# A change to a kernel

A Trainium2 kernel in raw Bass. Each change is traced through the code before it is run; then its result is given, and at the end why.

## The inputs

From the reference program:

~~~python
D_MODEL = 1024
BATCH = 1
SEQ = 512
DEPTH = 1
DEC_BATCH = 1
DEC_SEQ = 512
PAST_LEN = 128
GRID_W = 64
HEAD_DIM = 64
N_Q_HEADS = 8
N_KV_HEADS = 2
Q_GROUP = N_Q_HEADS // N_KV_HEADS
ATTN_W = N_Q_HEADS * HEAD_DIM
KV_W = N_KV_HEADS * HEAD_DIM
LRU_W = D_MODEL - ATTN_W
LRU_BLOCKS = 8
LRU_BLOCK_DIM = LRU_W // LRU_BLOCKS
CONV_W = 4
LRU_C = 8.0
N_EXPERTS = 16
EXPERT_CAPACITY_FACTOR = 2
D_EXPERT = D_MODEL
Q_BLOCK = 128
ROPE_THETA = 10000.0
EPS = 1e-6
IN_W = ATTN_W + 2 * KV_W + 2 * LRU_W
kernel_name = "hybrid_gqa_rglru_ec_moe_encoder"
_drawn_inputs = setup_inputs
def setup_inputs(seed: int = 0) -> dict:
    key = jax.random.key(seed)
    ks = jax.random.split(key, 20)
    f32 = jnp.float32
    nrm = lambda k, shape, s: jax.random.normal(k, shape, f32) * s
    u = jax.random.uniform(ks[12], (DEPTH, 2, LRU_W), f32, minval=0.9, maxval=0.999)
    a_base = u ** (1.0 / LRU_C)
    lam = jnp.log(a_base) - jnp.log1p(-a_base)
    return {
        "x_prompt": nrm(ks[0], (BATCH, SEQ, D_MODEL), 1.0),
        "x_sample": nrm(ks[1], (DEC_BATCH, DEC_SEQ, D_MODEL), 1.0),
        "norm1_g": 1.0 + nrm(ks[2], (DEPTH, D_MODEL), 0.02),
        "w_in": nrm(ks[3], (DEPTH, D_MODEL, IN_W), D_MODEL ** -0.5),
        "q_norm_g": 1.0 + nrm(ks[4], (DEPTH, HEAD_DIM), 0.02),
        "k_norm_g": 1.0 + nrm(ks[5], (DEPTH, HEAD_DIM), 0.02),
        "conv_w": nrm(ks[6], (DEPTH, CONV_W, LRU_W), CONV_W ** -0.5),
        "conv_b": nrm(ks[7], (DEPTH, LRU_W), 0.02),
        "lru_w_r": nrm(ks[8], (DEPTH, 2, LRU_BLOCKS, LRU_BLOCK_DIM, LRU_BLOCK_DIM), LRU_BLOCK_DIM ** -0.5),
        "lru_b_r": nrm(ks[9], (DEPTH, 2, LRU_W), 0.02),
        "lru_w_i": nrm(ks[10], (DEPTH, 2, LRU_BLOCKS, LRU_BLOCK_DIM, LRU_BLOCK_DIM), LRU_BLOCK_DIM ** -0.5),
        "lru_b_i": nrm(ks[11], (DEPTH, 2, LRU_W), 0.02),
        "lru_lambda": lam,
        "w_out": nrm(ks[13], (DEPTH, D_MODEL, D_MODEL), D_MODEL ** -0.5),
        "norm2_g": 1.0 + nrm(ks[14], (DEPTH, D_MODEL), 0.02),
        "router_w": nrm(ks[15], (DEPTH, D_MODEL, N_EXPERTS), D_MODEL ** -0.5),
        "exp_w_gate": nrm(ks[16], (DEPTH, N_EXPERTS, D_MODEL, D_EXPERT), D_MODEL ** -0.5),
        "exp_w_up": nrm(ks[17], (DEPTH, N_EXPERTS, D_MODEL, D_EXPERT), D_MODEL ** -0.5),
        "exp_w_down": nrm(ks[18], (DEPTH, N_EXPERTS, D_EXPERT, D_MODEL), D_EXPERT ** -0.5),
    }
def setup_inputs(seed=0):
    import zlib
    import numpy as np
    out = dict(_drawn_inputs(seed))
    spreads = {}
    factors = {'norm1_g': 3.412,
     'q_norm_g': 8.0,
     'k_norm_g': 8.0,
     'lru_b_r': 8.0,
     'lru_b_i': 7.82,
     'norm2_g': 3.828}
    for name, (base, spread) in spreads.items():
        noise = np.random.default_rng([zlib.crc32(name.encode()), seed]).standard_normal(out[name].shape)
        drawn = base * np.exp(spread * noise) if base else spread * noise
        out[name] = __import__('jax').numpy.asarray(drawn.astype(out[name].dtype))
    for name, factor in factors.items():
        out[name] = (out[name] * factor).astype(out[name].dtype)
    return out
~~~

## The kernel

This version passes the check below. Parts that the changes do not touch are left out, as marked.

~~~python
from contextlib import ExitStack
import concourse.bass as bass
from concourse import mybir
F32 = mybir.dt.float32
F32R = mybir.dt.float32r
U32 = mybir.dt.uint32
ALU = mybir.AluOpType
ACT = mybir.ActivationFunctionType
AX_X = mybir.AxisListType.X
P = 128
SEQS = 2
GRID_W = 64
ROPE_THETA = 10000.0
EPS = 1e-6
LRU_C = 8.0
CONV_LEFT = 2
def layer_program(nc, x0, x1, norm1_g, w_in, q_norm_g, k_norm_g, conv_w, conv_b, lru_w_r, lru_b_r,
                  lru_w_i, lru_b_i, lru_lambda, w_out, norm2_g, router_w, w_gate, w_up, w_down,
                  rope_cos, rope_sin, y):
    S, D = x0.shape[1], x0.shape[2]
    T = SEQS * S
    NB = T // P
    BPS = S // P
    KC = D // P
    HD = q_norm_g.shape[1]
    LRU_W = lru_lambda.shape[2]
    CT = LRU_W // P
    ATTN_W = D - LRU_W
    HQ = ATTN_W // HD
# ... lines 30 to 34 left out
    E = router_w.shape[2]
    CAP = 2 * S // E
    assert SEQS * CAP == P and HD * 2 == P
    h2_rows = nc.dram_tensor("h2_rows", (T, D), F32, kind="Internal").ap()
    GW = 256
    XR0, GATE0 = QKV, QKV + LRU_W
    GROUPS = [("xr", 0, XR0), ("xr", 2, XR0 + GW), ("qkv", 2 * GW, 2 * GW), ("qkv", 0, 0), ("qkv", GW, GW),
# ... lines 42 to 46 left out
    sem = lambda name: ctx.enter_context(nc.semaphore(name))
    base = -(-nc.sbuf_base // 64) * 64
    K = 1024
    def at(name, offset, shape, dt):
# ... lines 51 to 58 stand in the diff
    root1 = small[:, 16:24]
# ... lines 60 to 66 stand in the diff
    hT_hi = at("hT_hi", R1, [P, KC, T], F32R)
    hT_lo = at("hT_lo", R1 + 32 * K, [P, KC, T], F32R)
    w_raw = at("w_raw", R1 + 64 * K, [P, KC, GW], F32)
    w_hi = at("w_hi", R1 + 72 * K, [P, 2, KC, GW], F32R)
    w_lo = at("w_lo", R1 + 88 * K, [P, 2, KC, GW], F32R)
    XP = S + TAPS - 1
# ... lines 73 to 82 left out
    mult = [at(f"mult{d}", R3 + (16 + 16 * d) * K, [P, T], F32) for d in range(2)]
# ... lines 84 to 97 left out
    NH = HQ + KVH
# ... lines 99 to 114 left out
    pairs = [R6 + 12 * K + 6 * K * i for i in range(BPS)] + [R1 + 120 * K + 512]
    q_pair = [at(f"q_pair{i}", o, [P, HQ, 2, HD], F32) for i, o in enumerate(pairs)]
    k_pair = [at(f"k_pair{i}", o + 4 * K, [P, KVH, 2, 2, HD], F32) for i, o in enumerate(pairs)]
# ... lines 118 to 130 stand in the diff
        R1 + 64 * K + 8 * K * k for k in range(2)]
    wo_hi = [at(f"wo_hi{k}", o, [P, D], F32R) for k, o in enumerate(wo_at)]
    wo_lo = [at(f"wo_lo{k}", o + 4 * K, [P, D], F32R) for k, o in enumerate(wo_at)]
    wo_raw = [at(f"wo_raw{k}", o + 4 * K, [P, D], F32) for k, o in enumerate(wo_at)]
# ... lines 135 to 144 stand in the diff
    RAW0 -= RAW0 % 64
    raw_gate = at("raw_gate", RAW0, [P, 4, 2, D], F32)
    raw_down = at("raw_down", R1 + 64 * K, [P, 4, 2, D], F32)
    raw_up = at("raw_up", R1 + 96 * K, [P, 4, 2, D], F32)
    SPLIT = 6
    e_hi = at("e_hi", R1 + 8 * K, [P, SPLIT, D], F32R)
    e_lo = at("e_lo", R1 + 32 * K, [P, SPLIT, D], F32R)
    xs = at("xs", R1 + 56 * K, [P, 2, D], F32)
    xsT_hi = at("xsT_hi", SM, [P, 2, KC, P], F32R)
    xsT_lo = at("xsT_lo", SM + 8 * K, [P, 2, KC, P], F32R)
    silu = at("silu", SM + 16 * K, [P, D], F32)
    hid = at("hid", SM + 20 * K, [P, D], F32)
    hidT_hi = at("hidT_hi", SM + 24 * K, [P, KC, P], F32R)
# ... lines 158 to 164 stand in the diff
    g1_loaded, vec_loaded = sem("g1_loaded"), sem("vec_loaded")
    pool_ready, ident_zeroed = sem("pool_ready"), sem("ident_zeroed")
# ... lines 167 to 171 left out
    vec_t, vec_copied = sem("vec_t"), sem("vec_copied")
# ... lines 173 to 185 left out
    scores_done, max_done, exp_done, recip_done, prob_done = (
        sem("scores_done"), sem("max_done"), sem("exp_done"), sem("recip_done"), sem("prob_done"))
    probT_done, probT_hi_done, probT_lo_done = sem("probT_done"), sem("probT_hi_done"), sem("probT_lo_done")
    pv_done, mixA_hi_done, mixA_lo_done = sem("pv_done"), sem("mixA_hi_done"), sem("mixA_lo_done")
    consts3_loaded, mixL_hi_done, mixL_lo_done = sem("consts3_loaded"), sem("mixL_hi_done"), sem("mixL_lo_done")
    wo_loaded = [sem(f"wo_loaded{k}") for k in range(KC)]
    wo_hi_done, wo_lo_done = sem("wo_hi_done"), sem("wo_lo_done")
    xa_loaded = sem("xa_loaded")
    outproj_done, x2_done, sumsq2_done, root2_done, h2_done = (
# ... lines 195 to 204 stand in the diff
    row_hi, row_lo, row_used = sem("row_hi"), sem("row_lo"), sem("row_used")
    idx_copied, xs_loaded, xsT_done, xsT_hi_done, xsT_lo_done = (
        sem("idx_copied"), [sem(f"xs_loaded{i}") for i in range(2)], sem("xsT_done"), sem("xsT_hi_done"), sem("xsT_lo_done"))
# ... lines 208 to 214 left out
        before = sum(GROUPS[i][0] == kind for i in range(g))
# ... lines 216 to 226 left out
    LRU_AT = {}
# ... lines 228 to 256 left out
        first = [step for step in LRU_AT.get(n, []) if step[0] == "scan"]
# ... lines 258 to 266 left out
    HEADS = SEQS * HQ
    UNITS = HEADS * BPS
# ... lines 269 to 274 left out
        first = 3 + 7 * i
# ... lines 276 to 280 left out
    WO_EARLY = 6
# ... lines 282 to 301 left out
    def pair_cols(head):
        kv = head % HQ // (HQ // KVH)
        first = 2 * HD * kv + (HD if head % 2 == 0 else 0)
        return slice(first, first + 2 * HD)
    def v_of(v):
# ... lines 307 to 318 stand in the diff
                    for n in range(P // BD):
                        sp.dma_start(bd_raw[n * BD:(n + 1) * BD, 2 * d + m, n * BD:(n + 1) * BD],
# ... lines 321 to 359 left out
        sp.dma_start(g2b[:, :], norm2_g[0:1, :].to_broadcast([P, D])).then_inc(consts3_loaded, 16)
        sp.dma_start(router[:, :, :], router_w[0].rearrange("(k p) e -> p k e", p=P)).then_inc(consts3_loaded, 16)
        sp.wait_ge(pv_done, UNITS)
        def load(raw, i, w, e, loaded):
            sp.dma_start(raw[:, i, :, :], w[0, e, 2 * i * P:2 * (i + 1) * P, :].rearrange("(r p) n -> p r n", p=P)
                         if isinstance(e, int) else
# ... lines 366 to 372 stand in the diff
                    load(raw_gate, i, w_gate, 0, gate_loaded)
            if b:
                c = b - 1
# ... lines 376 to 394 stand in the diff
        def step_loads(e, first=False):
            for i in range(4):
                if first and i == 2:
                    for p in range(2):
                        sp.wait_ge(xs_loaded[p], 16)
# ... lines 400 to 414 left out
    def _(pool):
# ... lines 416 to 462 left out
        for kind, n in attn:
            if kind == "split_lo" and n >= 2 * WO_EARLY:
                i, cols = (n - 2 * WO_EARLY) // 2, slice(n % 2 * S, (n % 2 + 1) * S)
                pool.wait_ge(mixL_hi_done, n - 2 * WO_EARLY + 1)
                pool.tensor_tensor(mixL_lo[:, i, cols], lru_out[:, i, cols], mixL_hi[:, i, cols].bitcast(F32), ALU.subtract).then_inc(mixL_lo_done, 1)
            elif kind == "slot" and 0 <= n - 1 < UNITS:
                u = n - 1
# ... lines 470 to 482 stand in the diff
        for e in range(4):
# ... lines 484 to 493 stand in the diff
            pool.wait_ge(ys_done, e + 2)
            pool.sem_inc(scatter_ready, 1)
            pool.indirect_dma_start(y, bass.IndirectOffsetOnAxis(ap=idx_now[:, 2:3], axis=0), ys[:, :], None, compute_op=ALU.add).then_inc(scattered, 16)
            pool.wait_ge(scattered, e * 16 + 16)
            pool.sem_inc(ys_free, 1)
        pool.sem_inc(ys_free, 1)
        with pool.Fori(0, (E - 4) // 2) as pair:
            e = pair * 2
# ... lines 502 to 514 stand in the diff
            if kind == "square":
                if n == 0:
# ... lines 517 to 520 left out
                act.activation(qk_sq[:, n % 2, :], qkv[:, n, 0:QK], ACT.Square).then_inc(qk_sq_done, 1)
# ... lines 522 to 524 left out
            elif kind == "hi":
# ... lines 526 to 530 left out
                for copy in range(2):
                    ins = act.activation(k_pair[i][:, :, 0, copy, :].bitcast(F32R),
# ... lines 533 to 616 left out
        for kind, n in attn:
# ... lines 618 to 636 left out
            elif kind == "slot":
# ... lines 638 to 649 left out
                if u < UNITS:
                    if u == 0:
                        act.wait_ge(gated, SEQS * CT)
                    act.wait_ge(max_done, u + 1)
                    if u >= PROB_SLOTS:
                        act.wait_ge(probT_done, BPS * ((u - PROB_SLOTS) // BPS + 1))
                    act.activation(prob[:, u % PROB_SLOTS, :], bank[:, u % 2, :], ACT.Exp, bias=row_stat[:, 0, u:u + 1],
                                   accum_out=row_stat[:, 1, u:u + 1]).then_inc(exp_done, 1)
# ... lines 658 to 684 stand in the diff
            if isinstance(row, int) and 16 <= row < 19:
                act.wait_ge(row_used, row - 11)
            elif not isinstance(row, int) or row >= SPLIT:
                act.wait_ge(row_used, first + back if back >= 0 else first - -back)
            act.activation(e_hi[:, (8 * m + j) % SPLIT, :], raw[:, j // 2, j % 2, :], ACT.Copy).then_inc(row_hi, inc)
        def turn_hi(out, done, count, out_done):
# ... lines 691 to 696 left out
        def results(e):
            act.wait_ge(ys_free, e + 1)
            act.activation(ys[:, :], bank[:, 4:6, :].rearrange("p a b -> p (a b)"), ACT.Copy,
                           scale=gate_all[:, e:e + 1] if isinstance(e, int) else gate_all[:, bass.ds(e, 1)]).then_inc(ys_done, 1)
        def step_hi(e, parity):
# ... lines 702 to 705 left out
            for j in range(8):
                hi_row(n, 1, raw_down, down_loaded, (e + 1) * 16, j)
                if j == 5:
                    act.wait_ge(hid_done, e + 1)
# ... lines 710 to 718 stand in the diff
        turn_hi(xsT_hi[:, 1, :, :], xsT_done, 2, xsT_hi_done)
        for j in range(8):
# ... lines 721 to 745 left out
    def _(pe):
# ... lines 747 to 751 left out
        for step in steps:
            kind, arg = step[0], step[1:]
            if kind == "normalise":
# ... lines 755 to 760 left out
                for h in range(2):
                    for k in range(4):
                        ins = pe.transpose(bank[:, 4 + 2 * (b % 2) + h, k * P:(k + 1) * P],
# ... lines 764 to 771 stand in the diff
                what, c0, _ = GROUPS[g]
                if g == 0 and j % 2 == 0:
# ... lines 774 to 779 left out
                if what == "qkv":
                    for i in range(2):
                        tok = slice((2 * j + i) * P, (2 * j + i + 1) * P)
                        for k in range(KC):
                            ins = product(bank[:, j, i * GW:(i + 1) * GW], hT_hi[:, k, tok], hT_lo[:, k, tok],
                                          wh[:, k, :], wl[:, k, :], k == 0, k == KC - 1)
                else:
                    ch = slice((j % 2) * P, (j % 2 + 1) * P)
                    tok = slice((j // 2) * S, (j // 2 + 1) * S)
                    for k in range(KC):
                        ins = product(bank[:, j, :], wh[:, k, ch], wl[:, k, ch], hT_hi[:, k, tok], hT_lo[:, k, tok],
                                      k == 0, k == KC - 1)
                ins.then_inc(proj_done, 1)
            elif kind == "gates":
# ... lines 794 to 798 left out
                for m in range(2):
                    for s in range(SEQS):
                        tok = slice(s * S, (s + 1) * S)
                        ins = product(bank[:, 4 + 2 * m + s, :], bd_hi[:, 2 * d + m, :], bd_lo[:, 2 * d + m, :],
                                      xc_hi[:, tok], xc_lo[ct][:, tok], True, True)
                ins.then_inc(gates_done, 1)
        def transposes(out_bank, pieces, done):
# ... lines 806 to 812 stand in the diff
                if k < ATTN_W // P:
                    pe.wait_ge(mixA_lo_done, k + 1)
# ... lines 815 to 821 stand in the diff
            return ins
        for kind, n in attn:
# ... lines 824 to 836 left out
            elif kind == "slot":
# ... lines 838 to 854 left out
                if 0 <= v < UNITS:
                    head, kc = divmod(v, BPS)
                    pair, s = head // 2, head // HQ
                    if kc == 0 and head % 2 == 0 and pair:
                        pe.wait_ge(mixA_lo_done, pair if pair < PAIRS_ONE_BANK else pair - 1)
                    pe.wait_ge(v_lo_done, 1)
                    pe.wait_ge(v_zeroed, 2)
                    pe.wait_ge(probT_lo_done, v + 1)
# ... lines 863 to 905 stand in the diff
                    cols = slice(h * 512, (h + 1) * 512)
                    ins = product(bank[:, first_bank + h, :], l_hi[:, j, :], l_lo[:, j, :], e_hi[:, slot, cols], e_lo[:, slot, cols],
                                  j == 0, j == 7)
                ins.then_inc(row_used, inc_last if j == 7 else 1)
        def turn_tokens(loaded, parity):
            pe.wait_ge(xs_loaded[parity], loaded)
            for h in range(2):
                transposes(6 + h, [xs[:, parity, (4 * h + i) * P:(4 * h + i + 1) * P] for i in range(4)], xsT_done)
        def turn_hidden(e):
            pe.wait_ge(hid_done, e + 1)
            for h in range(2):
# ... lines 917 to 923 stand in the diff
        rows(0, 2, 2, xsT_hi[:, 0, :, :], xsT_lo[:, 0, :, :], {})
        def step_pe(e, parity, more):
            n = (e + 1) * 24
            other = 1 - parity
            def hidden():
                pe.wait_ge(xsT_lo_done, e * 2 + 4)
# ... lines 930 to 951 left out
    def _(dve):
        own = [0]
        def link(ins):
            own[0] += 1
            ins.then_inc(dve_step, 1)
            dve.wait_ge(dve_step, own[0])
# ... lines 958 to 1006 left out
        for step in steps:
            kind, arg = step[0], step[1:]
            if kind == "normalise":
# ... lines 1010 to 1019 left out
                if b < NB:
# ... lines 1021 to 1025 left out
                    dve.scalar_tensor_tensor(out=x_norm[:, b % 2, :], in0=x_nat[:, b, :], scalar=rstd1[:, b:b + 1],
                                             in1=g1b[:, :], op0=ALU.mult, op1=ALU.mult).then_inc(xn_ready, 1)
                if b and b != BPS:
                    empty_turned(b - 1)
            elif kind == "w_lo":
                g, = arg
                dve.wait_ge(whi_done, g + 1)
                dve.tensor_tensor(w_lo[:, g % 2, :, :], w_raw[:, :, :], w_hi[:, g % 2, :, :].bitcast(F32),
# ... lines 1034 to 1040 stand in the diff
                link(dve.tensor_scalar(sp_neg, lam, -1.0, None, ALU.mult))
                dve.tensor_tensor(sp_abs, lam, sp_neg, ALU.max).then_inc(sp_abs_done, 1)
                dve.tensor_scalar(sp_pos, sp_neg, 0.0, None, ALU.max)
                dve.wait_ge(sp_exp_done, 1)
                link(dve.tensor_scalar(sp_den, sp_exp, 2.0, None, ALU.add))
# ... lines 1046 to 1106 left out
        for kind, n in attn:
# ... lines 1108 to 1115 left out
            elif kind == "slot":
# ... lines 1117 to 1126 left out
                if 0 <= u - 1 < UNITS:
                    dve.wait_ge(exp_done, u)
                    dve.reciprocal(row_stat[:, 2, u - 1:u], row_stat[:, 1, u - 1:u]).then_inc(recip_done, 1)
                if 0 <= t < UNITS:
                    dve.wait_ge(probT_hi_done, t + 1)
                    dve.tensor_tensor(probT_lo[:, t % BPS, :], bank[:, 2 + t % BPS, :], probT_hi[:, t % BPS, :].bitcast(F32),
                                      ALU.subtract).then_inc(probT_lo_done, 1)
# ... lines 1134 to 1186 stand in the diff
            dve.wait_ge(row_hi, first + (8 * m + j + 1))
            dve.tensor_tensor(e_lo[:, slot, :], raw[:, j // 2, j % 2, :], e_hi[:, slot, :].bitcast(F32), ALU.subtract).then_inc(row_lo, inc)
        def turn_lo(out, hi, hi_done, count, done):
            for h in range(2):
                dve.wait_ge(hi_done, count + (h + 1))
                dve.tensor_tensor(out[:, 4 * h:4 * h + 4, :], bank[:, 6 + h, :].rearrange("p (k t) -> p k t", k=4),
                                  hi[:, 4 * h:4 * h + 4, :].bitcast(F32), ALU.subtract).then_inc(done, 1)
# ... lines 1194 to 1247 left out
    S, D = inputs["x_prompt"].shape[1:]
# ... lines 1249 to 1257 left out
~~~

## The check

Each version is built for the chip and then run in the instruction-level simulator with its race detector on. The run must end, and the outputs must be finite and agree with the reference within bounds. A version can fail by a data race, a semaphore race, a deadlock, NaN or inf, wrong values, a read of memory that it has not written, or a refusal by the build. The simulator fills memory that was never written with NaN and refuses most reads of bytes that still belong to an earlier tile. The race detector takes semaphore waits and drains, with what follows from them, as order. Queue order serves between TensorE's matmuls and transposes, except in the row-tile case below; on another engine it does not order a compute instruction's write after an earlier compute instruction's read, whatever the distance. It also counts as data races, when nothing orders them, two engines on one PSUM bank and 32-partition quadrant, reads included; two matmuls from different row tiles of one tiling mode into one bank and quadrant; and two Pool instructions in which different Q7 cores both read or both write the same 16 partitions, the cores being counted from each operand's start partition. A wait on an engine's compute instruction covers its earlier compute instructions. Most reads of SBUF or PSUM bytes last written under another tensor's name are refused, padding included.

## Change 1, to the kernel above

~~~diff
--- before.py
+++ after.py
@@ -51,8 +51,9 @@
         return nc.alloc_sbuf_tensor_at(name, shape, dt, offset=base + offset)
     ident = at("ident", 0, [P, P], F32)
     small = at("small", 512, [P, 256], F32)
-    vec_rows = at("vec_rows", 1536, [44, P], F32)
-    vecs = at("vecs", 2048, [P, 44], F32)
+    VECS = 44 + D // P
+    vec_rows = at("vec_rows", 1536, [VECS, P], F32)
+    vecs = at("vecs", 2048, [P, VECS], F32)
     SM = 2560
     eps = small[:, 0:1]
     sumsq1 = small[:, 8:16]
@@ -60,7 +61,7 @@
     rstd1 = small[:, 24:32]
     sp_neg, sp_abs, sp_exp, sp_den, sp_z, sp_z2, sp_p, sp_pos = (small[:, 32 + 8 * i:40 + 8 * i] for i in range(8))
     lru_c, neg_c, neg_2c = (small[:, 96 + 8 * i:104 + 8 * i] for i in range(3))
-    V_CONVW, V_CONVB, V_BR, V_BI, V_LAM = 0, 16, 20, 28, 36
+    V_CONVW, V_CONVB, V_BR, V_BI, V_LAM, V_G2 = 0, 16, 20, 28, 36, 44
     lru_out = at("lru_out", SM, [P, CT, T], F32)
     qkv = at("qkv", SM + 16 * K, [P, NB, QKV], F32)
     R1 = SM + 40 * K
@@ -118,13 +119,14 @@
     assert R6 + 36 * K + 768 <= nc.sbuf_usable_end - base
     assert QK * 4 == 2560 and VW * NB * 4 == 10 * K
     QUIET = R1 + 48 * K
-    h2T = at("h2T", QUIET, [P, 2, KC, P], F32)
+    x2T = at("x2T", QUIET, [P, 2, KC, P], F32)
     g2b = at("g2b", QUIET + 8 * K, [P, D], F32)
     router = at("router", QUIET + 12 * K, [P, KC, E], F32)
     R5 = QUIET + 12 * K + 512
     aff_e = at("aff_e", R5, [P, NB, E], F32)
-    aff_pad = at("aff_pad", R5 + 512, [P, BPS, 48], F32)
-    aff_stat = at("aff_stat", R5 + 512 + 768, [P, 3, NB], F32)
+    aff = at("aff", R5 + 512, [P, NB, E], F32)
+    aff_stat = at("aff_stat", R5 + 1024, [P, 4, NB], F32)
+    x2_stat = at("x2_stat", R5 + 1024 + 128, [P, 4, NB], F32)
     mixL_hi = at("mixL_hi", R1 + 32 * K, [P, CT, T], F32R)
     mixL_lo = at("mixL_lo", SM, [P, CT, T], F32R)
     wo_at = [SM + 16 * K + 8 * K * k for k in range(3)] + [R1 + 102 * K + 8 * K * k for k in range(3)] + [
@@ -135,10 +137,12 @@
     x_again = at("x_again", R1 + 80 * K, [P, D], F32)
     x2 = at("x2", R1 + 84 * K, [P, 2, D], F32)
     h2 = at("h2", R1 + 92 * K, [P, 2, D], F32)
-    aff_work = at("aff_work", R1, [48, 2, S], F32)
-    top_val = at("top_val", R1 + 4 * K, [48, CAP], F32)
-    top_idx = at("top_idx", R1 + 4 * K + 256, [48, CAP], U32)
-    stacked = at("stacked", R1 + 4 * K + 512, [E, 2, P], F32)
+    FINDS, QUADS = 2, 4
+    work = at("work", R1 + 128 * K, [P, FINDS, S], F32)
+    stacked = at("stacked", R1 + 132 * K, [E, 2, P], F32)
+    top_val = at("top_val", R1 + 133 * K, [P, FINDS * 8], F32)
+    top_idx = at("top_idx", R1 + 133 * K + 64, [P, FINDS * 8], U32)
+    first_row = small[:, 123:124]
     idx_all = at("idx_all", SM - 256, [P, E], U32)
     gate_all = at("gate_all", SM - 128, [P, E], F32)
     RAW0 = nc.sbuf_usable_end - base - 32 * K
@@ -158,7 +162,7 @@
     hidT_lo = at("hidT_lo", SM + 28 * K, [P, KC, P], F32R)
     ys = at("ys", SM + 32 * K, [P, D], F32)
     idx_now = at("idx_now", SM + 36 * K, [P, 4], U32)
-    assert RAW0 >= R1 + 128 * K
+    assert RAW0 >= R1 + 133 * K + 128
     assert R3 + 36 * K <= nc.sbuf_usable_end - base, (R3 + 36 * K, nc.sbuf_usable_end - base)
     bank = nc.alloc_psum_tensor("bank", [P, 8, 512], F32)
     x_loaded = [sem(f"x_loaded{b}") for b in range(NB)]
@@ -195,10 +199,13 @@
         sem("outproj_done"), sem("x2_done"), sem("sumsq2_done"), sem("root2_done"), sem("h2_done"))
     x2_stored = [sem(f"x2_stored{i}") for i in range(2)]
     h2_stored = [sem(f"h2_stored{i}") for i in range(2)]
-    h2T_done, h2T_out, logits_done = sem("h2T_done"), sem("h2T_out"), sem("logits_done")
-    aff_shifted, aff_exp_done, aff_done, affT_done = sem("aff_shifted"), sem("aff_exp_done"), sem("aff_done"), sem("affT_done")
-    stacked_done, stackedT_done, routed = sem("stacked_done"), sem("stackedT_done"), sem("routed")
-    pad_zeroed = sem("pad_zeroed")
+    x2T_done, x2T_out, logits_done, router_done = sem("x2T_done"), sem("x2T_out"), sem("logits_done"), sem("router_done")
+    root_bias_done = sem("root_bias_done")
+    aff_shifted, aff_exp_done, aff_done, affT_done, affT_out = (
+        sem("aff_shifted"), sem("aff_exp_done"), sem("aff_done"), sem("affT_done"), sem("affT_out"))
+    top_done, found, vals_stacked, idx_stacked = sem("top_done"), sem("found"), sem("vals_stacked"), sem("idx_stacked")
+    stackedT_done, routed = sem("stackedT_done"), sem("routed")
+    work_zeroed, first_done = sem("work_zeroed"), sem("first_done")
     gate_loaded = [sem(f"gate_loaded{i}") for i in range(4)]
     down_loaded = [sem(f"down_loaded{i}") for i in range(4)]
     up_loaded = [sem(f"up_loaded{i}") for i in range(4)]
@@ -307,12 +314,17 @@
         return v[:, :, HD:HD + 2 * HD * KVH].rearrange("p b (g w) -> p b g w", g=KVH)[:, :, :, 0:HD]
     def v_in(qkv):
         return qkv[:, :, QK:QKV].rearrange("p b (g w) -> p b g w", g=KVH)
+    def stack(copy, s, find, what, top, done):
+        for q in range(QUADS):
+            slot = CAP * s + 32 * find + 8 * q
+            ins = copy(stacked[:, what, slot:slot + 8], top[32 * q:32 * q + E, 8 * find:8 * find + 8])
+        ins.then_inc(done, 1)
     block = ctx.enter_context(nc.Block())
     @block.sync
     def _(sp):
         rows = [(0, conv_w[0].rearrange("t (c p) -> (t c) p", p=P)), (16, conv_b[0].rearrange("(c p) -> c p", p=P)),
                 (20, lru_b_r[0].rearrange("d (c p) -> (d c) p", p=P)), (28, lru_b_i[0].rearrange("d (c p) -> (d c) p", p=P)),
-                (36, lru_lambda[0].rearrange("d (c p) -> (d c) p", p=P))]
+                (36, lru_lambda[0].rearrange("d (c p) -> (d c) p", p=P)), (44, norm2_g[0].rearrange("(c p) -> c p", p=P))]
         def load_bd(ct):
             for d in range(2):
                 for m, w in enumerate((lru_w_r, lru_w_i)):
@@ -366,7 +378,7 @@
                          w[0, bass.ds(e, 1), 2 * i * P:2 * (i + 1) * P, :].rearrange("o (r p) n -> p (o r) n", p=P)).then_inc(loaded[i], 16)
         for b in range(NB):
             if b:
-                sp.wait_ge(x2_done, b)
+                sp.wait_ge(x2_done, 2 * b)
             sp.dma_start(x_again[:, :], (x0 if b < BPS else x1)[0, (b % BPS) * P:(b % BPS + 1) * P, :]).then_inc(xa_loaded, 16)
             if b == 0:
                 for i in range(4):
@@ -376,19 +388,19 @@
                 sp.dma_start(y[c * P:(c + 1) * P, :], x2[:, c % 2, :]).then_inc(x2_stored[c % 2], 16)
                 sp.wait_ge(h2_done, c + 1)
                 sp.dma_start(h2_rows[c * P:(c + 1) * P, :], h2[:, c % 2, :]).then_inc(h2_stored[c % 2], 16)
-        sp.wait_ge(outproj_done, NB)
+        sp.wait_ge(outproj_done, 2 * NB)
         for i in range(1, 4):
             load(raw_up, i, w_up, 0, up_loaded)
         for i in range(2):
             load(raw_down, i, w_down, 0, down_loaded)
-        sp.wait_ge(x2_done, NB)
+        sp.wait_ge(x2_done, 2 * NB)
         sp.dma_start(y[(NB - 1) * P:NB * P, :], x2[:, (NB - 1) % 2, :]).then_inc(x2_stored[(NB - 1) % 2], 16)
         sp.wait_ge(h2_done, NB)
         sp.dma_start(h2_rows[(NB - 1) * P:NB * P, :], h2[:, (NB - 1) % 2, :]).then_inc(h2_stored[(NB - 1) % 2], 16)
         for i in range(2):
             sp.wait_ge(x2_stored[i], 16 * (NB // 2))
             sp.wait_ge(h2_stored[i], 16 * (NB // 2))
-        sp.wait_ge(h2T_done, 2 * NB)
+        sp.wait_ge(x2T_done, 2 * NB)
         load(raw_up, 0, w_up, 0, up_loaded)
         for i in range(2, 4):
             load(raw_down, i, w_down, 0, down_loaded)
@@ -470,13 +482,17 @@
                 pool.wait_ge(recip_done, u + 1)
                 pool.tensor_scalar(prob[:, u % PROB_SLOTS, :], prob[:, u % PROB_SLOTS, :], row_stat[:, 2, u:u + 1], 1.0,
                                    ALU.mult, ALU.mult).then_inc(prob_done, 1)
-        pool.wait_ge(scores_done, UNITS)
-        pool.memset(aff_pad[:, :, :], 0.0).then_inc(pad_zeroed, 1)
-        pool.wait_ge(outproj_done, NB)
+        pool.wait_ge(probT_done, UNITS)
+        pool.memset(work[:, :, :], 0.0).then_inc(work_zeroed, 1)
+        pool.memset(top_val[:, :], 0.0).then_inc(work_zeroed, 1)
+        pool.wait_ge(consts3_loaded, 2 * 16)
+        pool.tensor_tensor(router[:, :, :], router[:, :, :], vecs[:, V_G2:V_G2 + KC].unsqueeze(2).to_broadcast([P, KC, E]),
+                           ALU.mult).then_inc(router_done, 1)
+        pool.wait_ge(outproj_done, 2 * NB)
         for j in range(SPLIT):
             pool.wait_ge(row_hi, j + 1)
             pool.tensor_tensor(e_lo[:, j, :], raw_gate[:, j // 2, j % 2, :], e_hi[:, j, :].bitcast(F32), ALU.subtract).then_inc(row_lo, 1)
-        pool.wait_ge(routed, 2)
+        pool.wait_ge(routed, 1)
         for i in range(2):
             pool.wait_ge(h2_stored[i], 16 * (NB // 2))
             pool.wait_ge(x2_stored[i], 16 * (NB // 2))
@@ -484,10 +500,8 @@
             p = e % 2
             if e >= 2:
                 pool.wait_ge(xsT_done, 2 * (e - 1))
-            pool.tensor_copy(idx_now[:, p:p + 1], idx_all[:, e:e + 1]).then_inc(idx_copied, 1)
-            pool.wait_ge(idx_copied, e + 1)
             pool.sem_inc(gather_ready, 1)
-            pool.indirect_dma_start(xs[:, p, :], None, h2_rows, bass.IndirectOffsetOnAxis(ap=idx_now[:, p:p + 1], axis=0)).then_inc(xs_loaded[p], 16)
+            pool.indirect_dma_start(xs[:, p, :], None, h2_rows, bass.IndirectOffsetOnAxis(ap=idx_all[:, e:e + 1], axis=0)).then_inc(xs_loaded[p], 16)
         def scatter_step(e, copied):
             pool.tensor_copy(idx_now[:, 2:3], idx_all[:, bass.ds(e, 1)] if not isinstance(e, int) else idx_all[:, e:e + 1]).then_inc(idx_copied, 1)
             pool.wait_ge(idx_copied, copied)
@@ -502,13 +516,13 @@
             for parity in range(2):
                 pool.wait_ge(xsT_done, e * 2 + (2 * parity + 6))
                 pool.tensor_copy(idx_now[:, parity:parity + 1], idx_all[:, bass.ds(e + (parity + 4), 1)]).then_inc(idx_copied, 1)
-                pool.wait_ge(idx_copied, e * 2 + (5 + 2 * parity))
+                pool.wait_ge(idx_copied, e * 2 + (1 + 2 * parity))
                 pool.sem_inc(gather_ready, 1)
                 pool.indirect_dma_start(xs[:, parity, :], None, h2_rows,
                                         bass.IndirectOffsetOnAxis(ap=idx_now[:, parity:parity + 1], axis=0)).then_inc(xs_loaded[parity], 16)
-                scatter_step(e + parity, e * 2 + (6 + 2 * parity))
+                scatter_step(e + parity, e * 2 + (2 + 2 * parity))
         for e in range(E - 4, E):
-            scatter_step(e, 4 + 2 * (E - 4) + e - (E - 4) + 1)
+            scatter_step(e, 2 * (E - 4) + e - (E - 4) + 1)
     @block.scalar
     def _(act):
         def prepare(kind, n=0):
@@ -658,27 +672,50 @@
         for k in range(WO_EARLY, KC):
             for half in range(2):
                 split_wo_hi(k, half)
-        for b in range(NB + 1):
-            if b < NB:
-                act.wait_ge(x2_done, b + 1)
-                if b:
-                    act.wait_ge(h2_done, b)
-                if b >= 2:
-                    act.wait_ge(h2_stored[b % 2], 16 * (b // 2))
-                    act.wait_ge(h2T_done, 2 * (b - 1))
-                act.activation(h2[:, b % 2, :], x2[:, b % 2, :], ACT.Square, accum_out=sumsq1[:, b:b + 1]).then_inc(sumsq2_done, 1)
-                act.wait_ge(sumsq2_done, b + 1)
-                act.activation(root1[:, b:b + 1], sumsq1[:, b:b + 1], ACT.Sqrt, scale=1.0 / D, bias=eps).then_inc(root2_done, 1)
+        def half_stat(b, h):
+            act.wait_ge(x2_done, 2 * b + h + 1)
+            if b and h == 0:
+                act.wait_ge(h2_done, b)
+            if b >= 2:
+                act.wait_ge(h2_stored[b % 2], 16 * (b // 2))
+            cols = slice(h * 512, (h + 1) * 512)
+            act.activation(h2[:, b % 2, cols], x2[:, b % 2, cols], ACT.Square, accum_out=x2_stat[:, h, b:b + 1]).then_inc(sumsq2_done, 1)
+            act.wait_ge(x2T_done, 2 * b + h + 1)
+            if b >= 2:
+                act.wait_ge(logits_done, b - 1)
+            act.activation(x2T[:, b % 2, 4 * h:4 * h + 4, :], bank[:, 4 + h, :].rearrange("p (k t) -> p k t", k=4),
+                           ACT.Copy).then_inc(x2T_out, 1)
+        def root(b):
+            act.wait_ge(root_bias_done, b + 1)
+            act.wait_ge(sumsq2_done, 2 * b + 2)
+            act.activation(root1[:, b:b + 1], x2_stat[:, 1, b:b + 1], ACT.Sqrt, scale=1.0 / D, bias=x2_stat[:, 2, b:b + 1]).then_inc(root2_done, 1)
+            act.activation(small[:, 122:123], eps, ACT.Exp)
+        def soft_exp(b):
+            act.wait_ge(aff_shifted, b + 1)
+            act.wait_ge(logits_done, b + 1)
+            act.activation(aff_e[:, b, :], bank[:, 7, b * E:(b + 1) * E], ACT.Exp, scale=rstd1[:, b:b + 1], bias=aff_stat[:, 1, b:b + 1],
+                           accum_out=aff_stat[:, 2, b:b + 1]).then_inc(aff_exp_done, 1)
+            if b < NB - 1:
+                act.activation(small[:, 122:123], eps, ACT.Sqrt)
+        def stack_vals(s, find):
+            act.wait_ge(top_done, CAP // 8 * s + QUADS * (find + 1))
+            copy = lambda out, top: act.activation(out, top, ACT.Copy)
+            stack(copy, s, find, 1, top_val, vals_stacked)
+            if find == 0:
+                act.wait_ge(found, FINDS * s + 1)
+                stack(copy, s, find, 0, top_idx, idx_stacked)
+        act.activation(small[:, 122:123], eps, ACT.Sqrt)
+        for b in range(NB):
+            half_stat(b, 0)
             if b:
-                c = b - 1
-                for h in range(2):
-                    act.wait_ge(h2T_done, 2 * c + h + 1)
-                    if c >= 2:
-                        act.wait_ge(logits_done, c - 1)
-                    act.activation(h2T[:, c % 2, 4 * h:4 * h + 4, :], bank[:, 4 + h, :].rearrange("p (k t) -> p k t", k=4),
-                                   ACT.Copy).then_inc(h2T_out, 1)
-        act.wait_ge(aff_shifted, 1)
-        act.activation(aff_e[:, :, :], aff_e[:, :, :], ACT.Exp).then_inc(aff_exp_done, 1)
+                soft_exp(b - 1)
+            if b == BPS + 2:
+                stack_vals(0, 0)
+            half_stat(b, 1)
+            root(b)
+            if b == BPS + 3:
+                stack_vals(0, 1)
+        soft_exp(NB - 1)
         def hi_row(first, m, raw, loaded, value, j, inc=1):
             row, back = first + (8 * m + j), 8 * m + j - (SPLIT - 1)
             act.wait_ge(loaded[j // 2], value)
@@ -710,9 +747,12 @@
                     silu_of(e + 1, n + 8)
             return n
         act.sem_inc(ys_done, 1)
-        act.wait_ge(outproj_done, NB)
+        act.wait_ge(outproj_done, 2 * NB)
         for j in range(SPLIT):
             hi_row(0, 0, raw_gate, gate_loaded, 16, j)
+            if j == 3:
+                stack_vals(1, 0)
+        stack_vals(1, 1)
         turn_hi(xsT_hi[:, 0, :, :], xsT_done, 0, xsT_hi_done)
         for j in range(SPLIT, 8):
             hi_row(0, 0, raw_gate, gate_loaded, 16, j, 9 if j == 7 else 1)
@@ -764,8 +804,8 @@
                                            x_norm[:, b % 2, (4 * h + k) * P:(4 * h + k + 1) * P], ident[:, :])
                     ins.then_inc(xt_done, 1)
             elif kind == "vectors":
-                pe.wait_ge(vec_loaded, 5 * 16)
-                pe.transpose(bank[:, 0, 0:44], vec_rows[:, :], ident[0:44, 0:44]).then_inc(vec_t, 1)
+                pe.wait_ge(vec_loaded, 6 * 16)
+                pe.transpose(bank[:, 0, 0:VECS], vec_rows[:, :], ident[0:VECS, 0:VECS]).then_inc(vec_t, 1)
                 pe.wait_ge(vec_copied, 1)
             elif kind == "project":
                 g, j = arg
@@ -806,7 +846,7 @@
             for i, piece in enumerate(pieces):
                 ins = pe.transpose(bank[:, out_bank, i * P:(i + 1) * P], piece, ident[:, :])
             ins.then_inc(done, 1)
-        def project_out(b, k):
+        def project_out(b, k, halves=(0, 1)):
             tok = slice(b * P, (b + 1) * P)
             if b == 0:
                 pe.wait_ge(wo_lo_done, 2 * (k + 1))
@@ -815,7 +855,7 @@
                 else:
                     pe.wait_ge(mixL_lo_done, 2 * (k - ATTN_W // P + 1))
             hi, lo, i = (mixA_hi, mixA_lo, k) if k < ATTN_W // P else (mixL_hi, mixL_lo, k - ATTN_W // P)
-            for h in range(2):
+            for h in halves:
                 cols = slice(h * 512, (h + 1) * 512)
                 ins = product(bank[:, 2 * (b % 2) + h, :], hi[:, i, tok], lo[:, i, tok], wo_hi[k][:, cols], wo_lo[k][:, cols],
                               k == 0, k == KC - 1)
@@ -863,43 +903,61 @@
                     blk, cols = BPS * s + kc, pair_cols(head)
                     product(bank[:, out_bank(pair), :], v_hi[:, blk, cols], v_lo[:, blk, cols], probT_hi[:, kc, :], probT_lo[:, kc, :],
                             head % 2 == 0 and kc == 0, head % 2 == 1 and kc == BPS - 1).then_inc(pv_done, 1)
-        for b in range(NB + 2):
-            if b < NB:
+        def turn_x2(b, h):
+            pe.wait_ge(x2_done, 2 * b + h + 1)
+            if b:
+                pe.wait_ge(x2T_out, 2 * (b - 1) + h + 1)
+            transposes(4 + h, [x2[:, b % 2, (4 * h + i) * P:(4 * h + i + 1) * P] for i in range(4)], x2T_done)
+        def logits_of(b, h):
+            pe.wait_ge(x2T_out, 2 * b + h + 1)
+            if b == 0 and h == 0:
+                pe.wait_ge(router_done, 1)
+            for k in range(4 * h, 4 * h + 4):
+                ins = pe.matmul(bank[:, 7, b * E:(b + 1) * E], x2T[:, b % 2, k, :], router[:, k, :], start=(k == 0), stop=(k == KC - 1))
+            if h:
+                ins.then_inc(logits_done, 1)
+        def turn_aff(b):
+            pe.wait_ge(aff_done, b + 1)
+            if b == BPS:
+                pe.wait_ge(affT_out, 2)
+            pe.transpose(bank[0:E, 6, (b % BPS) * P:(b % BPS + 1) * P], aff[:, b, :], ident[:, :]).then_inc(affT_done, 1)
+        for b in range(NB):
+            if b == 1:
+                pe.wait_ge(probT_lo_done, UNITS)
+                pe.wait_ge(mixA_lo_done, HEADS // 2)
+            ks = list(range(0 if b else WO_EARLY, KC))
+            middle = len(ks) // 2
+            for h in range(2):
                 if b >= 2:
-                    pe.wait_ge(x2_done, b - 1)
-                if b == 1:
-                    pe.wait_ge(probT_lo_done, UNITS)
-                    pe.wait_ge(mixA_lo_done, HEADS // 2)
-                for k in range(0 if b else WO_EARLY, KC):
-                    ins = project_out(b, k)
+                    pe.wait_ge(x2_done, 2 * (b - 2) + h + 1)
+                for k in ks[:middle]:
+                    project_out(b, k, (h,))
+                if h == 0 and b:
+                    turn_x2(b - 1, 1)
+                if h == 1:
+                    turn_x2(b, 0)
+                    if b:
+                        turn_aff(b - 1)
+                for k in ks[middle:]:
+                    ins = project_out(b, k, (h,))
                 ins.then_inc(outproj_done, 1)
-            c = b - 2
-            if 0 <= c < NB:
-                pe.wait_ge(h2T_out, 2 * (c + 1))
-                if c == 0:
-                    pe.wait_ge(consts3_loaded, 2 * 16)
-                for k in range(KC):
-                    ins = pe.matmul(bank[:, 7, c * E:(c + 1) * E], h2T[:, c % 2, k, :], router[:, k, :], start=(k == 0), stop=(k == KC - 1))
-                ins.then_inc(logits_done, 1)
-            c = b - 1
-            if 0 <= c < NB:
-                pe.wait_ge(h2_done, c + 1)
-                for h in range(2):
-                    if c:
-                        pe.wait_ge(h2T_out, 2 * (c - 1) + h + 1)
-                    transposes(4 + h, [h2[:, c % 2, (4 * h + i) * P:(4 * h + i + 1) * P] for i in range(4)], h2T_done)
-        pe.wait_ge(aff_done, 1)
-        for b in range(BPS):
-            ins = pe.transpose(bank[0:48, 6, b * P:(b + 1) * P], aff_pad[:, b, :], ident[:, :])
-        ins.then_inc(affT_done, 1)
-        pe.wait_ge(stacked_done, 1)
+                if h == 0 and b:
+                    logits_of(b - 1, 0)
+                    logits_of(b - 1, 1)
+        logits_of(NB - 1, 0)
+        turn_x2(NB - 1, 1)
+        logits_of(NB - 1, 1)
+        turn_aff(NB - 1)
+        pe.wait_ge(vals_stacked, FINDS * SEQS)
+        pe.wait_ge(idx_stacked, FINDS * SEQS)
         for i in range(2):
-            ins = pe.transpose(bank[:, 5, i * E:(i + 1) * E], stacked[:, i, :], ident[0:E, 0:E])
-        ins.then_inc(stackedT_done, 1)
+            pe.transpose(bank[:, 5, i * E:(i + 1) * E], stacked[:, i, :], ident[0:E, 0:E]).then_inc(stackedT_done, 1)
         def rows(first, m, first_bank, l_hi, l_lo, between, inc_last=1):
             for j in range(8):
                 if j in between:
                     between[j]()
+                if isinstance(first, int) and first == 0 and m == 0 and j == 4:
+                    pe.wait_ge(xsT_lo_done, 2)
                 pe.wait_ge(row_lo, first + (8 * m + j + 1))
                 slot = (8 * m + j) % SPLIT
                 for h in range(2):
@@ -917,7 +975,7 @@
                 transposes(6 + h, [hid[:, (4 * h + i) * P:(4 * h + i + 1) * P] for i in range(4)], hidT_done)
         pe.wait_ge(routed, 2)
         turn_tokens(16, 0)
-        pe.wait_ge(xsT_lo_done, 2)
+        pe.wait_ge(xsT_lo_done, 1)
         def tokens_1():
             turn_tokens(16, 1)
         rows(0, 0, 0, xsT_hi[:, 0, :, :], xsT_lo[:, 0, :, :], {6: tokens_1}, 9)
@@ -1034,7 +1092,7 @@
                                   ALU.subtract).then_inc(wlo_done, 1)
             elif kind == "vectors":
                 dve.wait_ge(vec_t, 1)
-                dve.tensor_copy(vecs[:, :], bank[:, 0, 0:44]).then_inc(vec_copied, 1)
+                dve.tensor_copy(vecs[:, :], bank[:, 0, 0:VECS]).then_inc(vec_copied, 1)
                 dve.wait_ge(vec_copied, 1)
             elif kind == "softplus":
                 lam = vecs[:, V_LAM:V_LAM + 2 * CT]
@@ -1134,53 +1192,103 @@
         for k in range(WO_EARLY, KC):
             for half in range(2):
                 split_wo_lo(k, half)
-        for b in range(NB):
-            dve.wait_ge(outproj_done, b + 1)
+        def x2_half(b, h):
+            dve.wait_ge(outproj_done, 2 * b + h + 1)
             dve.wait_ge(xa_loaded, 16 * (b + 1))
             if b >= 2:
                 dve.wait_ge(x2_stored[b % 2], 16 * (b // 2))
-            dve.tensor_tensor(x2[:, b % 2, :], bank[:, 2 * (b % 2):2 * (b % 2) + 2, :].rearrange("p a b -> p (a b)"),
-                              x_again[:, :], ALU.add).then_inc(x2_done, 1)
-            dve.wait_ge(sumsq2_done, b + 1)
-            r, v, t = rstd1[:, b:b + 1], small[:, 120:121], small[:, 121:122]
-            link(dve.tensor_scalar(v, sumsq1[:, b:b + 1], 1.0 / D, EPS, ALU.mult, ALU.add))
+                dve.wait_ge(x2T_done, 2 * (b - 2) + h + 1)
+                dve.wait_ge(h2_done, b - 1)
+            cols = slice(h * 512, (h + 1) * 512)
+            dve.tensor_tensor(x2[:, b % 2, cols], bank[:, 2 * (b % 2) + h, :], x_again[:, cols], ALU.add).then_inc(x2_done, 1)
+        def root_bias(b):
+            dve.wait_ge(sumsq2_done, 2 * b + 1)
+            dve.tensor_scalar(x2_stat[:, 2, b:b + 1], x2_stat[:, 0, b:b + 1], 1.0 / D, EPS, ALU.mult, ALU.add).then_inc(root_bias_done, 1)
+        def rstd2(b):
+            r, v, t = rstd1[:, b:b + 1], x2_stat[:, 3, b:b + 1], small[:, 121:122]
+            dve.wait_ge(sumsq2_done, 2 * b + 2)
+            dve.wait_ge(root_bias_done, b + 1)
+            link(dve.scalar_tensor_tensor(out=v, in0=x2_stat[:, 1, b:b + 1], scalar=1.0 / D, in1=x2_stat[:, 2, b:b + 1],
+                                          op0=ALU.mult, op1=ALU.add))
             dve.wait_ge(root2_done, b + 1)
             link(dve.reciprocal(r, root1[:, b:b + 1]))
             link(newton(r, v, t))
-            if b == 0:
+        def h2_half(b, h):
+            if b == 0 and h == 0:
                 dve.wait_ge(consts3_loaded, 2 * 16)
-            dve.scalar_tensor_tensor(out=h2[:, b % 2, :], in0=x2[:, b % 2, :], scalar=r, in1=g2b[:, :],
-                                     op0=ALU.mult, op1=ALU.mult).then_inc(h2_done, 1)
-        logits = bank[:, 7, 0:NB * E].rearrange("p (b e) -> p b e", b=NB)
-        spread = lambda v: v.unsqueeze(2).to_broadcast([P, NB, E])
-        dve.wait_ge(logits_done, NB)
-        link(dve.tensor_reduce(aff_stat[:, 0, :], logits, AX_X, ALU.max))
-        dve.tensor_tensor(aff_e[:, :, :], logits, spread(aff_stat[:, 0, :]), ALU.subtract).then_inc(aff_shifted, 1)
-        dve.wait_ge(aff_exp_done, 1)
-        link(dve.tensor_reduce(aff_stat[:, 1, :], aff_e[:, :, :], AX_X, ALU.add))
-        link(dve.reciprocal(aff_stat[:, 2, :], aff_stat[:, 1, :]))
-        dve.wait_ge(pad_zeroed, 1)
-        for s in range(SEQS):
-            blocks = slice(s * BPS, (s + 1) * BPS)
-            ins = dve.tensor_tensor(aff_pad[:, :, 32 * s:32 * s + E], aff_e[:, blocks, :],
-                                    spread(aff_stat[:, 2, :])[:, blocks, :], ALU.mult)
-        ins.then_inc(aff_done, 1)
-        dve.wait_ge(affT_done, 1)
-        dve.wait_ge(outproj_done, NB)
-        link(dve.tensor_copy(aff_work[:, 0, :], bank[0:48, 6, :]))
+            dve.wait_ge(sumsq2_done, 2 * b + 2)
+            cols = slice(h * 512, (h + 1) * 512)
+            ins = dve.scalar_tensor_tensor(out=h2[:, b % 2, cols], in0=x2[:, b % 2, cols], scalar=rstd1[:, b:b + 1], in1=g2b[:, cols],
+                                           op0=ALU.mult, op1=ALU.mult)
+            if h:
+                ins.then_inc(h2_done, 1)
+        def soft_shift(b):
+            dve.wait_ge(logits_done, b + 1)
+            link(dve.tensor_reduce(aff_stat[:, 0, b:b + 1], bank[:, 7, b * E:(b + 1) * E], AX_X, ALU.max, negate=True))
+            dve.tensor_tensor(aff_stat[:, 1, b:b + 1], aff_stat[:, 0, b:b + 1], rstd1[:, b:b + 1], ALU.mult).then_inc(aff_shifted, 1)
+        def soft_share(b):
+            dve.wait_ge(aff_exp_done, b + 1)
+            link(dve.reciprocal(aff_stat[:, 3, b:b + 1], aff_stat[:, 2, b:b + 1]))
+            dve.tensor_scalar(aff[:, b, :], aff_e[:, b, :], aff_stat[:, 3, b:b + 1], None, ALU.mult).then_inc(aff_done, 1)
+        dve.memset(first_row[0:P // 2, :], 0.0).then_inc(first_done, 1)
+        dve.memset(first_row[P // 2:P, :], float(S)).then_inc(first_done, 1)
+        def affinities(s, first, last):
+            dve.wait_ge(affT_done, BPS * s + last)
+            if first == 0:
+                dve.wait_ge(work_zeroed, 2)
+                if s:
+                    dve.wait_ge(found, FINDS * s)
+            cols = slice(first * P, last * P)
+            dve.tensor_copy(work[0:E, 0, cols], bank[0:E, 6, cols]).then_inc(affT_out, 1)
+            dve.wait_ge(affT_out, 2 * s + 1 + (first > 0))
+        def top_round(s, r):
+            def now(r):
+                return slice(32 * (r % QUADS), 32 * (r % QUADS) + E), r // QUADS
+            rows, f = now(r)
+            eight = slice(8 * f, 8 * f + 8)
+            if s:
+                dve.wait_ge(vals_stacked, FINDS * s)
+                dve.wait_ge(idx_stacked, FINDS * s)
+            dve.max(top_val[rows, eight], work[rows, f, :]).then_inc(top_done, 1)
+            dve.wait_ge(top_done, CAP // 8 * s + r + 1)
+            if r < CAP // 8 - 1:
+                rows_next, f_next = now(r + 1)
+                link(dve.match_replace(work[rows_next, f_next, :], top_val[rows, eight], work[rows, f, :], -1.0))
+            if r % QUADS == QUADS - 1:
+                used = 32 * (QUADS - 1) + E
+                dve.max_index(top_idx[0:used, eight], top_val[0:used, eight], work[0:used, f, :]).then_inc(found, 1)
+                if f:
+                    dve.wait_ge(found, FINDS * s + f + 1)
+                    stack(dve.tensor_copy, s, f, 0, top_idx, idx_stacked)
+        for b in range(NB):
+            x2_half(b, 0)
+            root_bias(b)
+            if b:
+                soft_shift(b - 1)
+                soft_share(b - 1)
+            x2_half(b, 1)
+            rstd2(b)
+            if b == NB - 1:
+                soft_shift(b)
+            h2_half(b, 0)
+            if b == NB - 1:
+                soft_share(b)
+            h2_half(b, 1)
+            if b == BPS:
+                affinities(0, 0, BPS - 1)
+                affinities(0, BPS - 1, BPS)
+            if b >= BPS and b < NB - 1:
+                for r in range(3 * (b - BPS), min(3 * (b - BPS) + 3, CAP // 8)):
+                    top_round(0, r)
+            if b == NB - 1:
+                affinities(1, 0, BPS - 1)
+        affinities(1, BPS - 1, BPS)
         for r in range(CAP // 8):
-            now, then = aff_work[:, r % 2, :], aff_work[:, (r + 1) % 2, :]
-            eight = slice(8 * r, 8 * r + 8)
-            link(dve.max(top_val[:, eight], now))
-            link(dve.max_index(top_idx[:, eight], top_val[:, eight], now))
-            if r < CAP // 8 - 1:
-                link(dve.match_replace(then, top_val[:, eight], now, -1.0))
-        link(dve.tensor_copy(stacked[:, 0, 0:CAP], top_idx[0:E, :]))
-        dve.tensor_scalar(stacked[:, 0, CAP:P], top_idx[32:32 + E, :], float(S), None, ALU.add)
-        dve.tensor_copy(stacked[:, 1, 0:CAP], top_val[0:E, :])
-        dve.tensor_copy(stacked[:, 1, CAP:P], top_val[32:32 + E, :]).then_inc(stacked_done, 1)
+            top_round(1, r)
         dve.wait_ge(stackedT_done, 1)
-        dve.tensor_copy(idx_all[:, :], bank[:, 5, 0:E]).then_inc(routed, 1)
+        dve.wait_ge(first_done, 2)
+        dve.tensor_scalar(idx_all[:, :], bank[:, 5, 0:E], first_row, None, ALU.add).then_inc(routed, 1)
+        dve.wait_ge(stackedT_done, 2)
         dve.tensor_copy(gate_all[:, :], bank[:, 5, E:2 * E]).then_inc(routed, 1)
         def lo_row(first, m, raw, j, inc=1):
             slot = (8 * m + j) % SPLIT
~~~

### Trace

1. Hunks in order.
   - Constants: `vec_rows` and `vecs` grow to 52; `V_G2` = 44.
   - SBUF map: `x2T`, `aff`, `aff_stat`, `x2_stat`, `work`, `stacked`, `top_val`, `top_idx`, `first_row`; a new bound on `RAW0`.
   - Semaphores: `x2T_*`, `root_bias_done`, `affT_out`, `top_done`, `found`, `vals_stacked`, `idx_stacked`, `first_done` and others.
   - Helper `stack`; SP loads a sixth vector row set and counts `x2_done`/`outproj_done` in halves.
   - Pool: memsets, `router` scaled by norm2, `idx_all` read directly for gathers, idx counts less 4.
   - ACT: `half_stat`, `root`, `soft_exp`, `stack_vals`.
   - PE: halved out-projection (banks 0-3), `turn_x2` (4, 5), `logits_of` (7), `turn_aff` (6), two stacked transposes (5).
   - DVE: halves of x2 and h2, per-block softmax, `affinities`, `top_round`, final `idx_all`/`gate_all`.

2. Vectors. LRU_W is 512, so the rows are 16+4+8+8+8 = 44, plus 8 for norm2. `vecs` spans 2048 to 2256 and `idx_all` starts at 2304. The wait is `6 * 16` for six loads. `ident[0:52, 0:52]` fits. Closed.

3. Space. `R1` = 2560 + 40960 = 43520. `work` ends at R1+132K, `stacked` at +133K, `top_val` and `top_idx` at +133K+128 = 179840. With 32 KiB of `raw_gate` the sum is 212608. The Trainium skill gives about 208 KiB usable (212992), leaving 384 bytes for `base`. `nc.sbuf_base` is not printed, so the assert is not shown to fail. R5 tensors end at R5+1280, against R5+1376 before. Tensors formerly at R1+128K are in left-out lines; `probT_done` at UNITS guards the memset there, and nothing further can be said.

4. Could the halved pipeline deadlock? At b=1, PE projects h=0, then `turn_x2(0, 1)` needs `x2_done` 2, from DVE's first trip. `logits_of(0, ·)` needs `x2T_out` 2, from ACT's `half_stat(0, 1)`. For h=1, `turn_x2(1, 0)` needs `x2_done` 3, given by `outproj_done` 3, already posted. `turn_aff(0)` needs `aff_done` 1: DVE `soft_share(0)` waits for `aff_exp_done` 1, and ACT `soft_exp(0)` follows `half_stat(1, 0)`, which needs `x2T_done` 3, posted by the `turn_x2(1, 0)` just issued. It runs. Trip 7 has the same shape. At the end, `logits_of(7, 1)` needs ACT's `half_stat(7, 1)`, which needs the preceding `turn_x2(7, 1)`. No cycle.

5. Bank 7: may PE write logits b while ACT or DVE reads logits b-1? `logits_of(b, 0)` in trip b+1 follows `turn_aff(b - 1)` in trip b, which waits `aff_done` b. That share waits for `aff_exp_done` b, after `aff_shifted` b. Both readers are finished; `logits_of(7, 0)`, after the loop, is covered by `turn_aff(6)`. The DVE max is linked before `aff_shifted`, so ACT and DVE do not meet there either.

6. Top-k. CAP = 64, eight rounds. Round 5 uses partitions 16 wide from 32, f=1; its slot is 32+8 = 40 = 8·5. `match_replace` moves the state to the next quadrant, so all four states remain for `max_index` over 112 partitions. Rows between are zeroed under the same names before `work_zeroed` 2. Both inputs start in one quadrant. `found` reaches 2 before s=1 overwrites `work`. `idx_stacked` is raised once by ACT and once by DVE per sequence, and waits use the totals 2 and 4; sequence 1's increments need later `top_done` values. Closed.

7. Bank 6, sequence 0. `affinities(0, 0, 3)` reads `bank[0:E, 6, 0:384]` after `affT_done` 3. Can `turn_aff(3)` be writing columns 384-511? DVE reaches the read after `x2_half(4, 1)`, which waited for `outproj_done` 10, and PE posts 10 after `turn_aff(3)` in trip 4. The wait covers it. `turn_aff(4)` waits `affT_out` 2. Closed.

8. Bank 6, sequence 1. `affinities(1, 0, BPS - 1)` waits `affT_done` 7, then reads bank 6, partitions 0-15, columns 0-383. What holds `turn_aff(7)`? Only `pe.wait_ge(aff_done, 8)`, since `b == BPS` is false. `aff_done` 8 is raised by `soft_share(7)`, which stands before `h2_half(7, 1)` and before this copy. PE may therefore write columns 384-511 in quadrant 0 while DVE reads. The copy's other waits, `found` 2 and `work_zeroed` 2, say nothing of `turn_aff(7)`; `outproj_done` 16 was posted before it. No order in either direction. The Trainium skill's PSUM page says that two engines on one bank and quadrant collide even at disjoint columns.

9. Bank 5 at the end. PE now attaches the increment to each transpose: `pe.transpose(bank[:, 5, i * E:(i + 1) * E], ...).then_inc(stackedT_done, 1)`. DVE waits `stackedT_done` 1 and reads `bank[:, 5, 0:E]` into `idx_all`. PE's i=1 transpose writes columns 16-31 of the same bank on all four quadrants, with no wait in between. DVE waits for 2 only after issuing its read, before `gate_all`. That is a second unordered pair, where the old code incremented once after both.

10. Other places, briefly. `h2` cleanup: ACT's square into `h2[:, b % 2]` waits `h2_stored`. `x2_half` waits `x2_stored`, `x2T_done` and `h2_done` b-1. `rstd1` reaches ACT through `aff_shifted`. Index counts: the first gathers no longer copy, so 1, 2, 3, 4 per pair matches `e * 2 + (1 + 2 * parity)`. Pool's wait on `routed` 1 suffices for `idx_all`; ACT's read of `gate_all` comes through PE's `routed` 2. Values look sound: logits from unnormalised x2 scaled by `rstd1`, with norm2 folded into `router`.

11. Weighing. The unclosed accesses are bank 6 in step 8 and bank 5 in step 9. Neither pair has an ordering semaphore on any schedule, and both fit the check's PSUM bank rule. Bank 6 is met first. No deadlock or wrong value was found ahead of them; the unseen `base` is a smaller risk of a build refusal. The forecast is a data race between PE and DVE on a PSUM bank.

Verdict before the run: it fails with a data race (chance of passing: 4 in 100).

### Result

The version failed with a data race.

~~~text
PsumBankConflict: PSUM bank conflict (core 0): PE WRITE(bank) and the earlier DVE READ(bank) both use PSUM bank 6, partitions 0-31, and nothing orders them: the earlier instruction is DVE instruction #585 and engine PE is only synchronized with DVE instructions through #583.
Prior Instruction I-7398 : DVE TensorCopy wait:S[found]>=2 out=[dt.float32@work_148_set:[[1024, 16], [1, 384]]] in=[dt.float32@bank_set+3072:[[4096, 16], [1, 384]]]  update:S[affT_out]++1
Current Instruction I-5271 :  PE Matmult wait:S[aff_done]>=8 out=[dt.float32@bank_set+3456:[[4096, 16], [1, 128]]] in=[dt.float32@ident_49_set:[[128, 128], [1, 128]], dt.float32@aff_116_set+112:[[128, 128], [1, 16]]] start_tensor_calc=True stop_tensor_calc=True is_transpose=True tile_size=(128, 32) tile_position=(0, 0)  update:S[affT_done]++1
~~~

## Trying a fix

Step 8 found this fault: DVE #585 copies 384 columns of bank 6 after `found` 2, while `turn_aff(7)` writes 128 columns there, held only by `aff_done` 8, raised earlier. The copy must precede that increment. Step 9's bank 5 pair is the same slip; its first read needs `stackedT_done` 2.

~~~diff
--- before.py
+++ after.py
@@ -1273,4 +1273,5 @@
             h2_half(b, 0)
             if b == NB - 1:
+                affinities(1, 0, BPS - 1)
                 soft_share(b)
             h2_half(b, 1)
@@ -1281,13 +1282,10 @@
                 for r in range(3 * (b - BPS), min(3 * (b - BPS) + 3, CAP // 8)):
                     top_round(0, r)
-            if b == NB - 1:
-                affinities(1, 0, BPS - 1)
         affinities(1, BPS - 1, BPS)
         for r in range(CAP // 8):
             top_round(1, r)
-        dve.wait_ge(stackedT_done, 1)
+        dve.wait_ge(stackedT_done, 2)
         dve.wait_ge(first_done, 2)
         dve.tensor_scalar(idx_all[:, :], bank[:, 5, 0:E], first_row, None, ALU.add).then_inc(routed, 1)
-        dve.wait_ge(stackedT_done, 2)
         dve.tensor_copy(gate_all[:, :], bank[:, 5, E:2 * E]).then_inc(routed, 1)
         def lo_row(first, m, raw, j, inc=1):
~~~

The early copy waits for `affT_done` 7, which needs only `aff_done` 7, so no cycle arises. DVE then waits for `affT_out` 3 before `soft_share(7)` raises `aff_done` 8, so `turn_aff(7)` follows the read. Both stacked transposes now precede both bank 5 reads, and no semaphore total changes. The remaining risk is the expert part, which the first run had not reached: the reduced `idx_copied` counts, the earlier `xsT_lo_done` wait and the values. Those recount well, so a pass is likely. Chance of passing: 85 in 100.

The patched version passed the check.

The pass confirms that both edits together build, end and agree in values; the patched version was not run on a chip. It cures the fault by order. `soft_share(7)` and `turn_aff(7)` now wait behind the copy, and the `idx_all` read no longer overlaps the second stacked transpose; a separate bank for that transpose would keep the overlap. No run tested the bank 5 edit alone. "needs only `aff_done` 7" is false: `turn_x2(7, 0)` stands earlier in PE's queue and needs `x2_done` 15, already raised. "The copy must precede that increment" is too strict: at its old place, a copy that waits for `affT_done` 8 would be ordered after `turn_aff(7)` instead.

## Why change 1 failed

The deciding rule, in the check and in the Trainium skill's PSUM page, goes by one bank and one 32-partition quadrant, so disjoint columns do not help. The kernel before read bank 6 once, after a single `affT_done` raised behind all four transposes.

The skill page measures such collisions on trn2 as hardware errors with bad reads, so on a chip the run can end with that error and wrong data if the accesses overlap in time; it was not run there.

The trace in hindsight. The forecast was right, and step 8 decided it. Step 9's second pair, on bank 5, is real by the same rule but was not reported; the patched version orders it as well, by waiting for both stacked transposes before the first read. Step 3 left `base` open: the version reached the simulator, so the build did not refuse it, and the patched version keeps the same map. Step 3's guard for `work` rested on left-out lines. The pass of the patched version also supports step 4's finding of no cycle.

To carry over. When a single whole-bank read is split into partial reads while the producer still fills other columns, check that each later write into that bank and quadrant is ordered with each partial read. A semaphore raised before the read does not order a write after it.
